# A change to a kernel

A Trainium2 kernel in raw Bass. Each change is traced through the code before it is run; then its result is given, and at the end why.

## The inputs

From the reference program:

~~~python
D_MODEL = 1024
BATCH = 1
SEQ = 256
DEPTH = 4
DEC_BATCH = 8
DEC_SEQ = 8
PAST_LEN = 2048
PAGE_SIZE = 128
N_MIXERS = 4
EPS = 1e-6
CHUNK = 128
D_A = D_MODEL
A_GROUPS = 8
A_GDIM = D_A // A_GROUPS
POOL_WINDOWS = (2, 4, 8, 16)
POOL_GROUPS = len(POOL_WINDOWS)
POOL_GDIM = D_MODEL // POOL_GROUPS
POOL_BUF = max(POOL_WINDOWS) - 1
D_C = D_MODEL
CONV_WIDTH = 31
CONV_BUF = CONV_WIDTH - 1
GDN_HEADS = 8
GDN_DK = 128
GDN_DV = 128
GDN_CONV = 4
GDN_BUF = GDN_CONV - 1
GDN_QKV = GDN_HEADS * (2 * GDN_DK + GDN_DV)
GDN_CHUNK = 64
D_FF = 2816
FFN_CONV = 3
FFN_BUF = FFN_CONV - 1
N_A = (DEPTH + 3) // 4
N_B = (DEPTH + 2) // 4
N_C = (DEPTH + 1) // 4
N_D = DEPTH // 4
kernel_name = 'hybrid_chunkmlp_pool_conformer_gdn_step'
F32 = jnp.float32
~~~

The reference program's inputs, by name, type and shape:

~~~text
x_prompt: float32 [1, 256, 1024]
x_sample: float32 [8, 8, 1024]
state_pool: float32 [1, 8, 15, 1024]
state_conv: float32 [1, 8, 30, 1024]
state_gdn_conv: float32 [1, 8, 3, 3072]
state_gdn_S: float32 [1, 8, 8, 128, 128]
state_ffn_conv: float32 [4, 8, 2, 2816]
norm_mix_g: float32 [4, 1024]
norm_ffn_g: float32 [4, 1024]
norm_final_g: float32 [1024]
a_w_in: float32 [1, 1024, 2048]
a_b_in: float32 [1, 2048]
a_ln_g: float32 [1, 1024]
a_ln_b: float32 [1, 1024]
a_w_s: float32 [1, 8, 128, 128]
a_b_s: float32 [1, 8, 128]
a_w_out: float32 [1, 1024, 1024]
b_w_grp: float32 [1, 4, 256, 256]
b_scale: float32 [1, 1024]
c_w_pw1: float32 [1, 1024, 2048]
c_b_pw1: float32 [1, 2048]
c_w_dw: float32 [1, 31, 1024]
c_b_dw: float32 [1, 1024]
c_ln_g: float32 [1, 1024]
c_ln_b: float32 [1, 1024]
c_w_pw2: float32 [1, 1024, 1024]
c_b_pw2: float32 [1, 1024]
d_w_qkv: float32 [1, 1024, 3072]
d_w_conv: float32 [1, 4, 3072]
d_w_ab: float32 [1, 1024, 16]
d_dt_bias: float32 [1, 8]
d_a_log: float32 [1, 8]
d_w_g: float32 [1, 1024, 1024]
d_o_norm_g: float32 [1, 128]
d_w_out: float32 [1, 1024, 1024]
f_w_up: float32 [4, 1024, 5632]
f_w_dw: float32 [4, 3, 2816]
f_b_dw: float32 [4, 2816]
f_w_down: float32 [4, 2816, 1024]
~~~

## The kernel

This version passes the check below. Parts that the changes do not touch are left out, as marked.

~~~python
from contextlib import ExitStack
import concourse.bass as bass
from concourse import mybir
F32 = mybir.dt.float32
F32R = mybir.dt.float32r
ACT = mybir.ActivationFunctionType
ALU = mybir.AluOpType
P = 128
D = 1024
KT = D // P
SEQ, NB, DEC = 256, 8, 8
NT = SEQ + NB * DEC
# ... lines 13 to 24 left out
CHUNK = 64
CHUNKS = SEQ // CHUNK
TW = 3 * P
# ... lines 28 to 70 left out
        self.eng, self.sem, self.n, self.off = eng, sem, 0, 0
# ... lines 72 to 85 left out
def trunk_kernel(nc, t, out, layers=DEPTH):
    ctx = ExitStack()
    with ctx:
        def sb(name, shape, dt=F32):
            return ctx.enter_context(nc.sbuf_tensor(name, shape, dt))
        def sem(name):
            return ctx.enter_context(nc.semaphore(name))
        bank = [ctx.enter_context(nc.psum_tensor(f"bank{i}", [P, 512], F32)) for i in range(8)]
# ... lines 94 to 101 left out
        Gf = nc.alloc_sbuf_tensor_at("Gf", [P, KT * NT], F32, offset=nc.sbuf_base - 4 * KT * NT)
        Gl = sb("Gl", [P, KT * NT], F32R)
        Gl_free = nc.alloc_sbuf_tensor_at("Gl_free", [P, KT * NT], F32, offset=nc.sbuf_base - 4 * KT * NT)
        Hh = sb("Hh", [P, FT * NT], F32R)
# ... lines 106 to 108 left out
        Hl = sb("Hl", [P, FT * NT], F32R)
        VT = nc.alloc_sbuf_tensor_at("VT", [P, KT * NT], F32, offset=nc.sbuf_base - 4 * FT * NT)
        Hl_spare = nc.alloc_sbuf_tensor_at("Hl_spare", [P, spare], F32, offset=nc.sbuf_base - 4 * spare)
        par = sb("par", [P, NCOL])
        R = sb("R", [P, NT])
        sd = sb("sd", [P, NT])
        ssq = sb("ssq", [P, NT])
        sq = [sb(f"sq{i}", [P, TW]) for i in range(2)]
        hbuf = [sb(f"hbuf{i}", [P, NT]) for i in range(2)]
        tmp = [sb(f"tmp{i}", [P, NT]) for i in range(2)]
        tmb = [sb(f"tmb{i}", [P, NT]) for i in range(2)]
        fpad = [sb(f"fpad{i}", [P, QW]) for i in range(2)]
        ftap = [sb(f"ftap{i}", [P, QW]) for i in range(2)]
        fsil = [sb(f"fsil{i}", [P, QW]) for i in range(2)]
        fst = sb("fst", [P, 24 * 24])
        fnew = sb("fnew", [P, 24 * 27])
        ones = sb("ones", [P, P])
        ident = sb("ident", [P, P])
        eps = sb("eps", [P, 1])
        spare1 = sb("spare1", [P, 1])
        M = sb("M", [P, ARENA])
        raw_full = [sem(f"raw_full{i}") for i in range(SLOTS)]
        hi_ready, lo_ready, unit_done = sem("hi_ready"), sem("lo_ready"), sem("unit_done")
        half_ready = sem("half_ready")
        evac = sem("psum_evacuated")
# ... lines 134 to 140 left out
        consts = sem("consts")
# ... lines 142 to 169 left out
        kq_ready, kb_ready, qe_ready, eg_ready = sem("kq_ready"), sem("kb_ready"), sem("qe_ready"), sem("eg_ready")
        diff_ready, decay_ready, kk_done, kv_turned = sem("diff_ready"), sem("decay_ready"), sem("kk_done"), sem("kv_turned")
        qt_ready = sem("qt_ready")
        kv_scaled, tt_ready, t_turned, t_ready = sem("kv_scaled"), sem("tt_ready"), sem("t_turned"), sem("t_ready")
# ... lines 174 to 179 stand in the diff
        vn_ready, ws_done, su_done, s_ready = sem("vn_ready"), sem("ws_done"), sem("su_done"), sem("s_ready")
        o_done, osq_ready, osum_done, osd_ready = sem("o_done"), sem("osq_ready"), sem("osum_done"), sem("osd_ready")
        end_std, end_inverse, end_spread = sem("end_std"), sem("end_inverse"), sem("end_spread")
        y_ready, y_stored, fout, stored = sem("y_ready"), sem("y_stored"), sem("fout"), sem("stored")
        def col(name, i=0):
            at = COL[name] + i if isinstance(i, int) else i + COL[name]
            return par[:, at:at + 1] if isinstance(at, int) else par[:, bass.ds(at, 1)]
        def tile_of(buf, m, width=NT):
            return buf[:, m * width:(m + 1) * width] if isinstance(m, int) else buf[:, bass.ds(m * width, width)]
# ... lines 189 to 246 left out
        dmask = place(6 * P + 2 * TW + NB)
        mlev = [dmask[:, i * P:(i + 1) * P] for i in range(6)]
        mstrict, mincl = dmask[:, 6 * P:6 * P + TW], dmask[:, 6 * P + TW:6 * P + 2 * TW]
        mseq = dmask[:, 6 * P + 2 * TW:]
        SS = two(NB * P)
        Sst = [sd[:, 0:P], sd[:, P:2 * P]]
        bx = two(NB * P)
        kh, kb, qh, vf, kdec = two(TW), two(TW), two(TW), two(TW), two(TW)
        LT, TT, kw = two(TW), two(TW), two(TW)
        WQ = two(2 * NT)
        VN = two(CHUNKS * P)
        VNs = [ssq[:, 0:P], ssq[:, P:2 * P]]
        vsT = two(2 * NB * DEC)
        cols = place(3 * 5 * HEADS)
# ... lines 261 to 269 stand in the diff
        LV = [[Gl_free[:, TW * i:TW * (i + 1)] for i in (x, 2 + x)]
              + [Gl_free[:, 4 * TW + 2 * P * i:4 * TW + 2 * P * (i + 1)] for i in (x, 2 + x)]
              + [Gf[:, 2 * NT + 2 * P * x:2 * NT + 2 * P * (x + 1)]] for x in range(2)]
        ftq = [stat[:, 0:QW], mixb[1][:, 0:QW]]
        AB, XG, G1, RW, RN = kh[0], kh[1], LT[0], LT[1], TT[0]
        gT, KD = TT[1], kw[0]
        rnc = kw[1][:, 0:48]
        d_out_banks = [bank[0], bank[1], bank[4], bank[5], bank[0], bank[1], bank[2], bank[3]]
        zeroed = [a[:, NT:TW] for a in (kh + vf)] + VN + [G1, RW, sq[0][:, NT:TW], sq[1][:, NT:TW]] \
            + [f[:, 0:3] for f in fpad]
        scr_g = nc.dram_tensor("scr_g", [HEADS, 2, NT], F32).ap()
        scr_n = nc.dram_tensor("scr_n", [2 * HEADS, NT], F32).ap()
        GDN_STORED = 18 + 1 + 2 * HEADS
        ZEROS = 9 + len(zeroed) + len(VNs)
        BETA, GC, KDEC, EG = 0, 32, 64, 96
# ... lines 285 to 290 stand in the diff
            return ap.rearrange("p (b t) -> p b t", b=NB)
        G_READY, RW_READY, RN_READY, ROWS_READY = 3, 4, 5, 6
        LN_READY, GT_READY, SQRT_READY, RW_READY_A, COLS_READY = 3, 4, 7, 9, 10
        PAIR_STEPS = 14
# ... lines 295 to 299 left out
        def _(sp):
            sp.dma_start(par[:, :], t["par"]).then_inc(par_in, 16)
            sp.dma_start(X[:, :], t["x"]).then_inc(x_in, 16)
            def load(name, l, b, k):
                u = b * 4 + (START[name, l] + k)
                if not isinstance(u, int) or u >= SLOTS:
# ... lines 306 to 463 left out
        def _(pool):
            pool.memset(ones[:, :], 1.0).then_inc(consts, 1)
            pool.memset(eps[:, :], EPS).then_inc(consts, 1)
            pool.memset(ident[:, :], 0.0).then_inc(consts, 1)
            pool.wait_ge(consts, 3)
            pool.affine_select(out=ident[:, :], in_=ident[:, :], compare_op=ALU.not_equal, fill=1.0,
                               base=0, pattern=[[-1, P]], channel_multiplier=1).then_inc(consts, 1)
            for i in range(2):
                pool.memset(fpad[i][:, :], 0.0).then_inc(consts, 1)
            def split_lo(u, k, w):
# ... lines 474 to 476 left out
                half = w // P // 2 * P
                pool.tensor_tensor(wlo[k][:, 0:half], raw[k][:, 0:half], whi[k][:, 0:half].bitcast(F32),
                                   ALU.subtract).then_inc(half_ready, 1)
                pool.tensor_tensor(wlo[k][:, half:w], raw[k][:, half:w], whi[k][:, half:w].bitcast(F32),
                                   ALU.subtract).then_inc(lo_ready, 1)
# ... lines 482 to 492 left out
            def product_pairs(m):
                p = product_slots(m)
                for j in range(0, ACTTAPS[m] - 1, 2):
                    pool.wait_ge(prod_ready, 5 * m + j + 2)
                    pool.tensor_tensor(p[j], p[j], p[j + 1], ALU.add).then_inc(prod_sums, 1)
            def product_sum(m):
# ... lines 499 to 501 left out
                pool.tensor_tensor(p[4], p[4], p[0], ALU.add).then_inc(prod_sums, 1)
# ... lines 503 to 505 left out
                pool.tensor_tensor(p[5], p[4], p[2], ALU.add).then_inc(prod_sums, 1)
            def last_product_sum():
                p, m = product_slots(KT - 1), KT - 1
                for n, (o, a, b) in enumerate(((0, 0, 2), (4, 4, 6), (1, 0, 4))):
                    pool.wait_ge(prod_sums, 4 * m + (2, 4, 6)[n])
                    pool.tensor_tensor(p[o], p[a], p[b], ALU.add).then_inc(prod_sums, 1)
                pool.wait_ge(conv_read, KT)
            def add_products(m):
# ... lines 514 to 516 left out
                pool.tensor_tensor(z, z, prod[m % 2][5], ALU.add).then_inc(prod_added, 1)
            def head_lo(h):
                for x in range(2):
                    pool.wait_ge(h_hi, h + (htile(3, False) + x + 1))
                    pool.tensor_tensor(tile_of(Hl, h + x), hbuf[x][:, :], tile_of(Hh, h + x).bitcast(F32),
                                       ALU.subtract).then_inc(h_ready, 1)
            def scaled_keys(b):
                for x in range(2):
                    if not (isinstance(b, int) and b == 0):
                        pool.wait_ge(tb_done, b * 10 + (x - 1))
                    pool.wait_ge(k_ready, b * 2 + (x + 1))
                    pool.tensor_tensor(kb[x][:, 0:NT], kh[x][:, 0:NT], beb[x], ALU.mult).then_inc(kb_ready, 1)
            def gdn_pair(b, last=False):
# ... lines 530 to 547 left out
                else:
                    scaled_keys(b + 1)
                    for x in range(2):
                        h = b * 2 + x
                        pool.wait_ge(nd_ready, h + 1)
                        pool.tensor_tensor(dec[x][:, 0:NT], mstrict[:, 0:NT], ndif[x], ALU.subtract).then_inc(diff_ready, 1)
                        pool.wait_ge(qt_ready, h + 1)
                        pool.tensor_tensor(deci[x], mincl[:, 0:NT], ndif[x], ALU.subtract).then_inc(diffi_ready, 1)
# ... lines 556 to 568 left out
            def pooling_bands(g):
# ... lines 570 to 596 left out
                pool.tensor_tensor(x[:, 0:P], x[:, 0:P], ident[:, :], ALU.subtract).then_inc(band_ready, 1)
                pool.tensor_tensor(y, y, ident[:, :], ALU.subtract).then_inc(band_ready, 1)
                G.wait()
                pool.tensor_tensor(n, n, ident[0:64, 0:64], ALU.subtract).then_inc(band_ready, 1)
# ... lines 601 to 618 left out
            for name, l, n, w in phases:
                u0, first = START[name, l], 0
                if name == "a_in":
# ... lines 622 to 625 left out
                    for ap, width in ((wsT, 128), (wbd, 64)):
                        v = ap.rearrange("p (g i) -> p g i", i=width)
                        pool.affine_select(out=v, in_=v, compare_op=ALU.is_ge, fill=0.0, base=0,
                                           pattern=[[0, KT], [1, width]], channel_multiplier=-1)\
                            .then_inc(consts, 1)
# ... lines 631 to 700 left out
                if name == "f_up" and l == 1 and l + 1 < layers:
                    pool.wait_ge(stored, 32)
                    if True:
                        pool.memset(zpad.rearrange("p (m c) -> p m c", c=CW)[:, :, 0:30], 0.0).then_inc(consts, 1)
        @block.tensor
        def _(pe):
# ... lines 707 to 726 left out
            def norm_stat(e):
                pe.wait_ge(ssq_ready, KT * (e + 1))
                if e == 0:
                    pe.wait_ge(consts, 1)
# ... lines 731 to 766 left out
            def turn_x(m):
# ... lines 768 to 773 left out
                nc.tensor.transpose(dst[0:64, 256:384], x[:, 256:320], ident[:, :]).then_inc(x_turned, 1)
# ... lines 775 to 788 left out
            def pool_tile(m):
                g, dst = m // 2, mixb[m % 2]
                B, C, px = bandr[g], band[g], pstT[:, m * P:(m + 1) * P]
# ... lines 792 to 817 left out
            def v_transposes(g):
# ... lines 819 to 824 left out
                nc.tensor.transpose(dst[0:64, 256:384], v[:, 256:320], ident[:, :]).then_inc(vT_done, 1)
# ... lines 826 to 843 left out
            pe.wait_ge(consts, 8)
# ... lines 845 to 932 left out
            if layers > 3:
# ... lines 934 to 945 left out
                def turn(dst, src, n=3, w=P):
                    for c in range(n):
                        ins = nc.tensor.transpose(dst[0:w, c * P:(c + 1) * P], src[:, c * w:(c + 1) * w], ident[:, :])
                    return ins
# ... lines 950 to 960 left out
                for k in range(16):
# ... lines 962 to 964 left out
                    if k == 5:
                        pe.wait_ge(consts, ZEROS)
                        pe.wait_ge(ab_v, G_READY)
                        turn(mixb[2], G1).then_inc(ab_t, 1)
# ... lines 969 to 974 left out
                    if k == 11:
                        pe.wait_ge(ab_v, RW_READY)
                        pe.wait_ge(ab_a, RW_READY_A)
                        turn(mixb[2], RW).then_inc(ab_t, 1)
                        pe.wait_ge(ab_v, RN_READY)
                        turn(mixb[0], rnc, w=16).then_inc(ab_t, 1)
                pe.wait_ge(ab_v, ROWS_READY)
                pe.wait_ge(ab_a, COLS_READY)
                for i in range(1, 6):
                    dst = mixb[2][:, (i - 1) * P:i * P] if i < 5 else mixb[0][:, 0:P]
                    nc.tensor.transpose(dst, mlev[i], ident[:, :]).then_inc(masks_turned, 1)
                pe.wait_ge(evac, u0 + 16)
                pe.wait_ge(qk_ready, 24)
                def gdn_pair(b):
# ... lines 989 to 994 stand in the diff
                            pe.wait_ge(ss_ready, b * 2 + (x - 1))
                        elif x == 1:
                            pe.wait_ge(masks_ready, 2)
                        pe.wait_ge(kb_ready, h + 1)
                        for c in T3:
                            nc.tensor.matmul(T(ba, c, (P, P, 64)[c]), T(kh[x], c), T(kb[x], c, (P, P, 64)[c]),
                                             start=True, stop=True)
                        pe.wait_ge(kq_ready, h + 1)
                        for c in T3:
                            ins = nc.tensor.matmul(T(bb, c, (P, P, 64)[c]), T(kh[x], c), T(qh[x], c, (P, P, 64)[c]),
                                                   start=True, stop=True)
                        ins.then_inc(kk_done, 1)
                        if not isinstance(b, int):
                            pe.wait_ge(osd_ready, b * 2 + (x - 1))
                            pe.wait_ge(og_ready, b * 2 + (x - 1))
                        turn(bc, kh[x])
                        pe.wait_ge(vf_ready, h + 1)
# ... lines 1012 to 1018 stand in the diff
                        else:
# ... lines 1020 to 1056 stand in the diff
                        pe.wait_ge(qt_ready, b * 2 + (x + 1))
                        for c in T3:
                            w = (P, P, 64)[c]
                            ins = nc.tensor.matmul(T(ba, c, w), T(kw[x], c), T(TT[x], c, w), start=True, stop=True)
                        ins.then_inc(w_done, 1)
                        nc.tensor.matmul(T(bb, 0), T(TT[x], 0), T(vp[x], 0), start=True, stop=True).then_inc(u_done, 1)
                    for x in range(2):
                        bc, bd = bank[4 * x + 2], bank[4 * x + 3]
                        pe.wait_ge(vn_ready, b * 8 + (x + 1))
                        nc.tensor.matmul(bc[:, 0:P], T(kdec[x], 0), T(VN[x], 0), start=True, stop=True).then_inc(su_done, 1)
                        nc.tensor.matmul(bd[:, 0:64], T(VN[x], 0), QT[x][:, 0:64], start=True, stop=True)
                    def samples_by_state(x):
                        h, ba = b * 2 + x, bank[4 * x]
# ... lines 1070 to 1078 left out
                    def turn_samples(x):
                        nc.tensor.transpose(bank[4 * x][0:64, P:2 * P], vsT[x][:, 64:128], ident[:, :]).then_inc(vs_turned, 1)
# ... lines 1081 to 1154 left out
        def _(act):
            def split_hi(u, full, k, w):
# ... lines 1157 to 1159 left out
                nc.scalar.activation(whi[k][:, 0:w], raw[k][:, 0:w], ACT.Copy).then_inc(hi_ready, 1)
# ... lines 1161 to 1172 left out
            def hidden_hi(t_, kt, i):
                act.wait_ge(h_mid, t_ + 1)
                separate(kt)
                nc.scalar.activation(tile_of(Hh, kt), hbuf[i][:, :], ACT.Copy).then_inc(h_hi, 1)
# ... lines 1177 to 1193 left out
            def history(j, i):
                nc.scalar.activation(in_pad(fpad[i], 2, 0, 2), tile_of(fst, j, 16).rearrange("p (b t) -> p b t", b=NB),
                                     ACT.Copy).then_inc(hist_ready, 1)
            def gate_hi(t_, kt, i):
                act.wait_ge(h_mid, t_ + 1)
                separate(kt)
                nc.scalar.activation(tile_of(Hh, kt), mixb[i][:, 0:NT], ACT.Copy).then_inc(h_hi, 1)
            def up_body(l, b, first=False, last=False):
                u0, h0 = START["f_up", l], htile(l, True)
                for i in range(2):
# ... lines 1204 to 1215 left out
                    nc.scalar.activation(new, tails(fpad[i], 2), ACT.Copy).then_inc(tail_ready, 1)
                    if not last:
                        history(j + 2, i)
            def down_body(l, b, last=False):
                u0 = START["f_down", l]
                for i in range(2):
# ... lines 1222 to 1226 left out
                    if l == 0 and 2 * b + i >= 2:
                        if 2 * b + i == KT - 2:
                            act.wait_ge(p_turned, 1)
                            for c in range(2):
                                nc.scalar.activation(pstT[:, 512 * c:512 * (c + 1)], acc[2 + c][0:120, :],
                                                     ACT.Copy).then_inc(pT_ready, 1)
                        x_columns(2 * b + i - 2)
            def x_columns(m):
                act.wait_ge(x_turned, m + 1)
                nc.scalar.activation(xT[m][:, 0:256], mixb[m % 2][:, 0:256], ACT.Copy)
                nc.scalar.activation(xT[m][0:64, 256:384], mixb[m % 2][0:64, 256:384], ACT.Copy).then_inc(xT_ready, 1)
# ... lines 1238 to 1262 left out
            act.wait_ge(consts, 2)
# ... lines 1264 to 1287 left out
            def mixed_hi(g):
                act.wait_ge(h_mid, g + 1)
                nc.scalar.activation(tile_of(Hh, g), hm[g % 4][:, :], ACT.Copy).then_inc(h_hi, 1)
# ... lines 1291 to 1318 left out
            if layers > 1:
# ... lines 1320 to 1327 left out
                def pooled_hi(m):
                    act.wait_ge(h_mid, htile(1, False) + m + 1)
                    nc.scalar.activation(tile_of(Hh, m), mixb[m % 2][:, 0:NT], ACT.Copy).then_inc(h_hi, 1)
# ... lines 1331 to 1342 left out
            if layers > 2:
                u0 = START["c_pw1", 2]
                for m in range(KT):
# ... lines 1346 to 1358 left out
                    nc.scalar.activation(rep[:, 0:32, :], overlapped(z), ACT.Copy).then_inc(rep_ready, 1)
# ... lines 1360 to 1385 left out
            if layers > 3:
# ... lines 1387 to 1393 left out
                def qk_history(n, st, i):
                    nc.scalar.activation(in_pad(fpad[i], 3, 0, 3), sampled(tile_of(fst, st, 24)),
                                         ACT.Copy).then_inc(qk_hist, 1)
                def qk_body(b, first=False, last=False):
                    for k in range(4):
# ... lines 1399 to 1414 left out
                        nc.scalar.activation(new, tails(fpad[i], 3), ACT.Copy).then_inc(qk_tail, 1)
# ... lines 1416 to 1427 left out
                def vg_half(b, x, last=False):
# ... lines 1429 to 1442 left out
                    nc.scalar.activation(new, tails(fpad[x], 3), ACT.Copy).then_inc(qk_tail, 1)
# ... lines 1444 to 1459 left out
                nc.scalar.activation(gT, mixb[2][:, 0:TW], ACT.Copy).then_inc(ab_a, 1)
                act.wait_ge(consts, ZEROS)
# ... lines 1462 to 1475 left out
                nc.scalar.activation(cols.rearrange("p (n f h) -> p n f h", n=3, f=5)[:, :, 0:4, :],
                                     mixb[2][:, 0:TW].rearrange("p (n f h) -> p n f h", n=3, f=4)[:, :, :, 0:HEADS],
                                     ACT.Copy).then_inc(ab_a, 1)
# ... lines 1479 to 1489 left out
                def values(b):
                    for x in range(2):
                        separate(b)
                        nc.scalar.activation(vf[x][:, 0:NT], tile_of(VT, b * 2 + x), ACT.Copy).then_inc(vf_ready, 1)
# ... lines 1494 to 1497 left out
                nc.scalar.activation(dmask[:, P:5 * P], mixb[2][:, :], ACT.Copy).then_inc(masks_ready, 1)
                nc.scalar.activation(mlev[5], mixb[0][:, 0:P], ACT.Copy).then_inc(masks_ready, 1)
                decays(0)
                def gdn_pair(b, last=False):
                    for x in range(2):
# ... lines 1503 to 1506 left out
                        for c in range(3):
                            k_ = h + (c * 5 * HEADS + C_BETA)
                            sc = cols[:, k_:k_ + 1] if isinstance(h, int) else cols[:, bass.ds(k_, 1)]
                            ins = nc.scalar.activation(vp[x][:, c * P:(c + 1) * P], bank[4 * x + 3][:, c * P:(c + 1) * P],
                                                       ACT.Copy, scale=sc)
# ... lines 1512 to 1523 stand in the diff
                            .then_inc(w_ready, 1)
                    if last:
                        for k in range(2, 4):
                            split_hi(START["d_out", 3] + k, 16 * ((START["d_out", 3] + k) // 4 + 1), k, UNIT)
                    else:
                        for x in range(2):
# ... lines 1530 to 1532 left out
                            for c in range(3):
                                a, z = c * P, min((c + 1) * P, NT)
                                k_ = h + (c * 5 * HEADS + C_GC)
                                sc = cols[:, k_:k_ + 1] if isinstance(h, int) else cols[:, bass.ds(k_, 1)]
# ... lines 1537 to 1540 left out
                    if not (isinstance(b, int) and b == 0):
                        for x in range(2):
                            hidden_hi(b * 2 + (htile(3, False) + x - 2), b * 2 + (x - 2), x)
                    for x in range(2):
                        act.wait_ge(o_done, b * 2 + (x + 1))
                        nc.scalar.activation(sq[x][:, 0:NT], bank[4 * x + 3][:, 0:NT], ACT.Square).then_inc(osq_ready, 1)
# ... lines 1547 to 1566 left out
        def _(dve):
            S = Steps(dve, dve_steps)
            vec = nc.vector
            def hidden_lo(t_, kt, i):
                dve.wait_ge(h_hi, t_ + 1)
                vec.tensor_tensor(tile_of(Hl, kt), hbuf[i][:, :], tile_of(Hh, kt).bitcast(F32),
                                  ALU.subtract).then_inc(h_ready, 1)
            def residual(e, m, i, first, run=ssq):
                if e < NORMS and e != 2:
                    dve.wait_ge(g_hi, m + (e * KT + 1))
                    vec.scalar_tensor_tensor(out=tile_of(Gl, m), in0=tile_of(X, m), scalar=col("gain", m + e * KT),
                                             in1=tile_of(Gh, m).bitcast(F32), op0=ALU.mult,
                                             op1=ALU.subtract).then_inc(g_ready, 1)
# ... lines 1580 to 1584 left out
                else:
                    dve.wait_ge(ssq_ready, m + e * KT)
                    end = isinstance(m, int) and m == KT - 1
                    vec.tensor_tensor((ssq if end else run)[:, 0:NT], run[:, 0:NT], sq[i][:, 0:NT],
                                      ALU.add).then_inc(ssq_ready, 1)
# ... lines 1590 to 1593 left out
            def gate_lo(t_, kt, i):
                dve.wait_ge(h_hi, t_ + 1)
                vec.tensor_tensor(tile_of(Hl, kt), mixb[i][:, 0:NT], tile_of(Hh, kt).bitcast(F32),
                                  ALU.subtract).then_inc(h_ready, 1)
            def up_front(l, j, u, i):
# ... lines 1599 to 1612 left out
                vec.scalar_tensor_tensor(out=ft[:, 0:n], in0=fp[:, 2:n + 2], scalar=col("f", w + 2),
                                         in1=ft[:, 0:n], op0=ALU.mult, op1=ALU.add).then_inc(tap_ready, 1)
# ... lines 1615 to 1636 left out
            def down_body(l, b, first=False):
                u0 = START["f_down", l]
                for i in range(2):
                    m = b * 2 + i
                    dve.wait_ge(unit_done, b * 8 + (u0 + 4 * i + 4))
                    vec.tensor_tensor(tile_of(X, m), acc[i][:, 0:NT], tile_of(X, m), ALU.add).then_inc(evac, 4)
# ... lines 1643 to 1657 left out
            def out_phase(name, l, add, banks=acc * 2):
                u0, run = START[name, l], mixb[2] if name == "d_out" else stat
                for m in range(KT):
                    dve.wait_ge(unit_done, u0 + m + 1)
                    add(m, banks[m][:, 0:NT], tile_of(X, m)).then_inc(evac, 1)
# ... lines 1663 to 1678 left out
            def v_centre(m):
                z = tile_of(V3, m)
                vec.scalar_tensor_tensor(out=z, in0=stat[:, 0:NT], scalar=-1.0 / D, in1=z,
                                         op0=ALU.mult, op1=ALU.add).then_inc(vcentred, 1)
            def mix_gate(g):
# ... lines 1684 to 1690 left out
                vec.tensor_tensor(sample(t_), sample(src),
                                  bs[:, 0:DEC].rearrange("p (n t) -> p n t", n=1).to_broadcast([P, NB, DEC]),
                                  ALU.add).then_inc(mix_read, 1)
# ... lines 1694 to 1697 left out
            def mixed_lo(g):
                dve.wait_ge(h_hi, g + 1)
                vec.tensor_tensor(tile_of(Hl, g), hm[g % 4][:, :], tile_of(Hh, g).bitcast(F32),
                                  ALU.subtract).then_inc(h_ready, 1)
            def v_sum(m):
# ... lines 1703 to 1706 left out
                vec.tensor_tensor(ssq[:, :] if m == KT - 1 else run, tile_of(V3, 0) if m == 1 else run, tile_of(V3, m),
                                  ALU.add).then_inc(v_sums, 1)
            def v_square_sum(m):
# ... lines 1710 to 1713 left out
                vec.tensor_tensor(ssq[:, :] if m == 3 else run, vsq[0][:, 0:NT] if m == 1 else run, vsq[m][:, 0:NT],
                                  ALU.add).then_inc(vsq_read, 2 if m == 1 else 1)
# ... lines 1716 to 1753 left out
            if layers > 1:
# ... lines 1755 to 1759 left out
                for g in range(4):
                    B, C = band[g], bandr[g]
                    vec.tensor_scalar(C[:, BAND0:BAND1], B[:, BAND0:BAND1], rcol[:, 0:1], None, ALU.mult).then_inc(band_scaled, 1)
                    vec.tensor_scalar(C[:, BAND1:BANDN], B[:, BAND1:BANDN], rcol[:, 1:2], None, ALU.mult).then_inc(band_scaled, 1)
# ... lines 1764 to 1766 left out
                def pooled_lo(m):
                    dve.wait_ge(h_hi, h0 + m + 1)
                    vec.tensor_tensor(tile_of(Hl, m), mixb[m % 2][:, 0:NT], tile_of(Hh, m).bitcast(F32),
                                      ALU.subtract).then_inc(h_ready, 1)
# ... lines 1771 to 1774 left out
                for m in range(KT):
                    x = tile_of(X, m)
                    dve.wait_ge(grp_done if m % 2 == 0 else unit_done, m // 2 + 1 + m % 2 * u0)
                    vec.scalar_tensor_tensor(out=x, in0=acc[m % 4][:, 0:NT], scalar=col("b_scale", m), in1=x,
                                             op0=ALU.mult, op1=ALU.add).then_inc(grp_evac if m % 2 == 0 else evac, 1)
# ... lines 1780 to 1783 left out
            if layers > 2:
# ... lines 1785 to 1787 left out
                dve.wait_ge(consts, 9)
# ... lines 1789 to 1796 left out
                def glu(m):
# ... lines 1798 to 1802 left out
                    vec.scalar_tensor_tensor(out=z[:, 30:at], in0=prompt(tmp[i]), scalar=col("c_b1", m * 2),
                                             in1=prompt(acc[1]), op0=ALU.add, op1=ALU.mult).then_inc(evac, 1)
                    vec.scalar_tensor_tensor(out=zs[:, :, 30:38], in0=sample(tmp[i]), scalar=col("c_b1", m * 2),
                                             in1=sample(acc[1]), op0=ALU.add, op1=ALU.mult).then_inc(z_ready, 1)
# ... lines 1807 to 1851 left out
                for m in range(KT):
                    z = tile_of(Z3, m)
                    vec.scalar_tensor_tensor(out=z, in0=acc[2][:, 0:NT], scalar=-1.0 / D, in1=z,
                                             op0=ALU.mult, op1=ALU.add).then_inc(centred, 1)
# ... lines 1856 to 1864 left out
                out_phase("c_pw2", 2, lambda m, ps, x: vec.scalar_tensor_tensor(
                    out=x, in0=ps, scalar=col("c_b2", m), in1=x, op0=ALU.add, op1=ALU.add))
                ffn(2)
            if layers > 3:
                dve.wait_ge(stored, 16 * 18)
                for ap in zeroed:
                    vec.memset(ap, 0.0).then_inc(consts, 1)
                S.mark(vec.memset(dc[:, 1:2], P * EPS))
                factor(std_ready, 7)
                for ap in VNs:
                    vec.memset(ap, 0.0).then_inc(consts, 1)
                dve.wait_ge(consts, ZEROS)
                dve.wait_ge(gdn_in, 32)
                dve.wait_ge(unit_done, START["d_ab", 3] + 4)
                vec.tensor_tensor(AB[:, 0:NT], acc[3][:, 0:NT], R[:, :], ALU.mult).then_inc(evac, 4)
                dve.wait_ge(evac, START["d_ab", 3] + 4)
                vec.tensor_scalar(XG[:, 0:NT], AB[:, 0:NT], col("d_dt"), None, ALU.add).then_inc(ab_v, 1)
                dve.wait_ge(ab_v, 1)
                vec.scalar_tensor_tensor(out=KD[:, 0:NT], in0=XG[:, 0:NT], scalar=-1.0, in1=XG[:, 0:NT],
                                         op0=ALU.mult, op1=ALU.max).then_inc(ab_v, 1)
                def qk_front(u, n, k, i, st):
# ... lines 1886 to 1894 left out
                    for c in range(1, 4):
                        S.wait()
                        ins = vec.scalar_tensor_tensor(out=ft, in0=fp[:, c:w + c], scalar=col("d_cw", st * 4 + c),
                                                       in1=ft, op0=ALU.mult, op1=ALU.add)
# ... lines 1899 to 1959 left out
                def differences(b, x, dst, mask):
# ... lines 1961 to 1963 left out
                    for c in range(3):
                        a, z = c * P, min((c + 1) * P, NT)
                        k_ = h + (c * 5 * HEADS + C_GC)
                        sc = cols[:, k_:k_ + 1] if isinstance(h, int) else cols[:, bass.ds(k_, 1)]
                        ins = vec.scalar_tensor_tensor(out=dst[x][:, a:z], in0=gcb[x][:, a:z], scalar=sc, in1=mask[:, a:z],
                                                       op0=ALU.subtract, op1=ALU.min)
# ... lines 1970 to 1972 left out
                def head_invert(h, x, i):
                    dve.wait_ge(osd_ready, h + (x + 1))
                    q = sq[x][:, NT // 4 * i:NT // 4 * (i + 1)]
                    S.mark(vec.reciprocal(q, q))
                def head_scale(h, x):
                    S.wait()
# ... lines 1979 to 1984 stand in the diff
                for dst, mask in ((dec, mstrict), (deci, mincl)):
                    for x in range(2):
                        differences(0, x, dst, mask)
                def gdn_pair(b, last=False):
                    later = not (isinstance(b, int) and b == 0)
                    for x in range(2):
                        h, (ba, bb, bc, bd) = b * 2 + x, bank[4 * x:4 * x + 4]
# ... lines 1992 to 1995 left out
                        S.mark(vec.tensor_tensor(tile3(Bm[x]), tile3(LT[x]), bcast(mlev[0], 3, P), ALU.mult))
                        S.wait()
                        vec.tensor_tensor(tile3(TT[x]), bcast(ident[:, :], 3, P), tile3(Bm[x]), ALU.subtract)\
                            .then_inc(tt_ready, 1)
                    for x in range(2):
                        h, (ba, bb, bc, bd) = b * 2 + x, bank[4 * x:4 * x + 4]
                        dve.wait_ge(kv_turned, h + 1)
                        for dst, src, name in ((kw[x], bc, C_BEG), (kdec[x], bc, C_KDEC)):
                            ins = vec.tensor_tensor(tile3(dst), tile3(src[:, 0:TW]), column(name, h).to_broadcast([P, 3, P]),
                                                    ALU.mult)
                            if name == C_KDEC:
                                ins.then_inc(kv_scaled, 1)
# ... lines 2008 to 2026 stand in the diff
                        if lev < 2:
                            dve.wait_ge(decay_ready, b * 4 + (lev + 3))
                            vec.tensor_tensor(QT[lev], bank[4 * lev + 1][:, 0:NT], deci[lev], ALU.mult).then_inc(qt_ready, 1)
                    for c in range(CHUNKS):
                        r = c % 2 * CHUNK
                        for x in range(2):
# ... lines 2033 to 2036 left out
                            vec.tensor_copy(VN[x][r:r + CHUNK, c * P:(c + 1) * P],
                                            bank[4 * x + 1][r:r + CHUNK, c * P:(c + 1) * P]).then_inc(vn_ready, 1)
                        if c == 0 and later:
                            dve.wait_ge(stored, b * 64 + 16 * 18)
                        if c == 3:
                            dve.wait_ge(vs_turned, b * 2 + 2)
                            vec.tensor_copy(VNs[1][0:64, :], bank[4][0:64, P:2 * P]).then_inc(vns_ready, 1)
                        for x in range(2):
                            bc = bank[4 * x + 2]
# ... lines 2046 to 2048 left out
                            else:
                                at = c * CHUNK + CHUNK - 1
                                dve.wait_ge(s_ready, b * 8 + (2 * (c - 1) + x + 1))
                                vec.scalar_tensor_tensor(out=Sst[x], in0=Sst[x], scalar=eg[x][:, at:at + 1], in1=bc[:, 0:P],
                                                         op0=ALU.mult, op1=ALU.add).then_inc(s_ready, 1)
# ... lines 2054 to 2058 left out
                        if c in (0, 2):
                            x = c // 2
                            dve.wait_ge(sv_done, b * 2 + (x + 1))
                            vec.tensor_copy(vsT[x], bank[4 * x][:, 0:P]).then_inc(vs_ready, 1)
                        if c == 2:
                            dve.wait_ge(vs_turned, b * 2 + 1)
                            vec.tensor_copy(VNs[0][0:64, :], bank[0][0:64, P:2 * P]).then_inc(vns_ready, 1)
# ... lines 2066 to 2169 left out
    lev = [((j // (2 * s) == q // (2 * s)) & (j % (2 * s) >= s) & (q % (2 * s) < s)) for s in (2, 4, 8, 16, 32)]
    lev = [(j // 2 == q // 2) & (j < q)] + lev
# ... lines 2172 to 2189 left out
        return np.ascontiguousarray(a).reshape(shape).astype(np.float32, copy=False)
# ... lines 2191 to 2219 left out
~~~

## The check

Each version is built for the chip and then run in the instruction-level simulator with its race detector on. The run must end, and the outputs must be finite and agree with the reference within bounds. A version can fail by a data race, a semaphore race, a deadlock, NaN or inf, wrong values, a read of memory that it has not written, or a refusal by the build. The simulator fills memory that was never written with NaN and refuses most reads of bytes that still belong to an earlier tile. The race detector takes semaphore waits and drains, with what follows from them, as order. Queue order serves between TensorE's matmuls and transposes, except in the row-tile case below; on another engine it does not order a compute instruction's write after an earlier compute instruction's read, whatever the distance. It also counts as data races, when nothing orders them, two engines on one PSUM bank and 32-partition quadrant, reads included; two matmuls from different row tiles of one tiling mode into one bank and quadrant; and two Pool instructions in which different Q7 cores both read or both write the same 16 partitions, the cores being counted from each operand's start partition. A wait on an engine's compute instruction covers its earlier compute instructions. Most reads of SBUF or PSUM bytes last written under another tensor's name are refused, padding included.

## Change 1, to the kernel above

~~~diff
--- before.py
+++ after.py
@@ -174,6 +174,7 @@
         masks_turned, masks_ready = sem("masks_turned"), sem("masks_ready")
         l_ready, lv_ready, bt_done, tm_ready = sem("l_ready"), sem("lv_ready"), sem("bt_done"), sem("tm_ready")
         lt_done, b_ready, tb_done, inv_ready = sem("lt_done"), sem("b_ready"), sem("tb_done"), sem("inv_ready")
+        inv_top, fold_ready = sem("inv_top"), sem("fold_ready")
         w_done, u_done, w_ready = sem("w_done"), sem("u_done"), sem("w_ready")
         sv_done, vs_ready, vs_turned, vns_ready = sem("sv_done"), sem("vs_ready"), sem("vs_turned"), sem("vns_ready")
         vx_ready, sdec_ready, sx_done, ss_ready = sem("vx_ready"), sem("sdec_ready"), sem("sx_done"), sem("ss_ready")
@@ -261,9 +262,11 @@
         dc = place(8)
         rqb, rkb, gcb = ([raw[2 + x][:, NT * i:NT * (i + 1)] for x in range(2)] for i in range(3))
         beb = [a[:, :] for a in tmp]
-        Tm = [bx[x][:, 0:TW] for x in range(2)]
+        Tc = [bx[x][:, 0:TW] for x in range(2)]
         VX = bx
         Bm, vp = kb, qh
+        Bc = [kb[x][:, 0:3 * CHUNK] for x in range(2)]
+        fold = Gf[:, 2 * NT + 4 * P:2 * NT + 4 * P + CHUNK]
         dec, QT, eg = fsil, [a[:, 0:NT] for a in ftap], tmb
         deci = [a[:, 3:3 + NT] for a in fpad]
         ndif = [Gf[:, 0:NT], Gf[:, NT:2 * NT]]
@@ -285,6 +288,12 @@
         C_BETA, C_GC, C_KDEC, C_EG, C_BEG = (HEADS * i for i in range(5))
         def tile3(ap):
             return ap.rearrange("p (n t) -> p n t", n=3)
+        def half(ap, n, i):
+            return ap[CHUNK * i:CHUNK * (i + 1), 0:n * P].rearrange("p (n t) -> p n t", n=n)[:, :, CHUNK * i:CHUNK * (i + 1)]
+        def twice(ap, n):
+            return ap[:, 0:n * CHUNK].rearrange("p (n d t) -> p n d t", n=n, d=1).to_broadcast([P, n, 2, CHUNK])
+        def pairs(ap, n):
+            return ap[:, 0:n * P].rearrange("p (n d t) -> p n d t", n=n, d=2)
         def bcast(ap, n, w):
             return ap.rearrange("p (n t) -> p n t", n=1).to_broadcast([P, n, w])
         def sampled(ap, n=DEC):
@@ -989,6 +998,8 @@
                     T3 = range(3)
                     def T(ap, c, w=P):
                         return ap[:, c * P:c * P + w]
+                    def C(ap, c):
+                        return ap[:, c * CHUNK:(c + 1) * CHUNK]
                     for x in range(2):
                         h, (ba, bb, bc, bd) = b * 2 + x, bank[4 * x:4 * x + 4]
                         if not isinstance(b, int):
@@ -1012,7 +1023,11 @@
                         turn(bd, vf[x]).then_inc(kv_turned, 1)
                     for x in range(2):
                         pe.wait_ge(tt_ready, b * 2 + (x + 1))
-                        turn(bank[4 * x], TT[x]).then_inc(t_turned, 1)
+                        if isinstance(b, int):
+                            pe.wait_ge(fold_ready, 1)
+                        for c in T3:
+                            ins = nc.tensor.matmul(C(bank[4 * x], c), T(TT[x], c), fold, start=True, stop=True)
+                        ins.then_inc(t_turned, 1)
                     def below(lev, x):
                         if lev == 0:
                             pe.wait_ge(t_ready, b * 2 + (x + 1))
@@ -1020,37 +1035,42 @@
                             pe.wait_ge(tm_ready, b * 8 + (2 * (lev - 1) + x + 1))
                         pe.wait_ge(lv_ready, b * 10 + (2 * lev + x + 1))
                         for c in range(3 if lev < 2 else 2):
-                            ins = nc.tensor.matmul(T(bank[4 * x], c), T(LV[x][lev], c), T(Tm[x], c), start=True, stop=True)
+                            ins = nc.tensor.matmul(C(bank[4 * x], c), T(LV[x][lev], c), T(Tc[x], c, CHUNK), start=True, stop=True)
                         ins.then_inc(lt_done, 1)
+                    def inverse_read(lev, x):
+                        pe.wait_ge(inv_ready, b * 10 + (2 * (lev - 1) + x + 1))
+                        pe.wait_ge(inv_top, b * 8 + (2 * (lev - 1) + x + 1))
                     def change(lev, x):
                         pe.wait_ge(b_ready, b * 10 + (2 * lev + x + 1))
                         if lev == 0:
                             pe.wait_ge(vp_ready, b * 2 + (x + 1))
                         else:
-                            pe.wait_ge(inv_ready, b * 10 + (2 * (lev - 1) + x + 1))
+                            inverse_read(lev, x)
                         for c in range(3 if lev < 2 else 2):
-                            ins = nc.tensor.matmul(T(bank[4 * x + 3], c), T(TT[x], c), T(Bm[x], c), start=True, stop=True)
+                            ins = nc.tensor.matmul(C(bank[4 * x + 3], c), T(TT[x], c), C(Bc[x], c), start=True, stop=True)
                         ins.then_inc(bt_done, 1)
-                    def change_turned(lev, x):
+                    def back(lev, x):
                         if lev == 0:
                             pe.wait_ge(kv_scaled, b * 2 + (x + 1))
-                        if lev == 4:
-                            pe.wait_ge(b_ready, b * 10 + (2 * lev + x + 1))
-                            pe.wait_ge(inv_ready, b * 10 + (2 * (lev - 1) + x + 1))
                         for c in range(3 if lev < 2 else 2):
+                            ins = nc.tensor.transpose(T(bank[4 * x + 2], c), T(Tc[x], c), ident[:, :])
+                        ins.then_inc(tb_done, 1)
+                    def last_change_turned(x):
+                        pe.wait_ge(b_ready, b * 10 + (8 + x + 1))
+                        inverse_read(4, x)
+                        for c in range(2):
                             ins = nc.tensor.matmul(T(bank[4 * x + 2], c), T(Bm[x], c), T(TT[x], c), start=True, stop=True)
                         ins.then_inc(tb_done, 1)
                     for lev in range(5):
-                        below(lev, 0)
-                        if lev > 0:
-                            change_turned(lev - 1, 1)
-                        below(lev, 1)
-                        if lev < 4:
-                            change(lev, 0)
-                        change_turned(lev, 0)
-                        if lev < 4:
-                            change(lev, 1)
-                    change_turned(4, 1)
+                        for x in range(2):
+                            below(lev, x)
+                            if lev > 0:
+                                back(lev - 1, x)
+                        for x in range(2):
+                            if lev < 4:
+                                change(lev, x)
+                            else:
+                                last_change_turned(x)
                     for x in range(2):
                         ba, bb, bc, bd = bank[4 * x:4 * x + 4]
                         pe.wait_ge(inv_ready, b * 10 + (9 + x))
@@ -1512,12 +1532,19 @@
                         ins.then_inc(vp_ready, 1)
                     for x in range(2):
                         act.wait_ge(t_turned, b * 2 + (x + 1))
-                        nc.scalar.activation(Tm[x], bank[4 * x][:, 0:TW], ACT.Copy).then_inc(t_ready, 1)
+                        nc.scalar.activation(pairs(Tc[x], 3), twice(bank[4 * x], 3), ACT.Copy).then_inc(t_ready, 1)
                     for lev in range(5):
-                        w = (3 if lev < 2 else 2) * P
+                        w = (3 if lev < 2 else 2) * CHUNK
+                        n = 3 if lev < 3 else 2
                         for x in range(2):
                             act.wait_ge(lt_done, b * 10 + (2 * lev + x + 1))
-                            nc.scalar.activation(Bm[x][:, 0:w], bank[4 * x][:, 0:w], ACT.Copy).then_inc(b_ready, 1)
+                            if lev < 4:
+                                nc.scalar.activation(Bc[x][:, 0:w], bank[4 * x][:, 0:w], ACT.Copy).then_inc(b_ready, 1)
+                            else:
+                                nc.scalar.activation(pairs(Bm[x], 2), twice(bank[4 * x], 2), ACT.Copy).then_inc(b_ready, 1)
+                            if lev > 0:
+                                act.wait_ge(tb_done, b * 10 + (2 * (lev - 1) + x + 1))
+                                nc.scalar.activation(half(TT[x], n, 0), half(bank[4 * x + 2], n, 0), ACT.Copy).then_inc(inv_top, 1)
                     for x in range(2):
                         act.wait_ge(w_done, b * 2 + (x + 1))
                         nc.scalar.activation(WQ[x][:, NT:2 * NT], bank[4 * x][:, 0:NT], ACT.Copy, scale=-1.0)\
@@ -1979,6 +2006,7 @@
                     dve.wait_ge(og_ready, h + (x + 1))
                     vec.tensor_tensor(hbuf[x][:, :], hbuf[x][:, :], sq[x][:, 0:NT], ALU.mult).then_inc(h_mid, 1)
                 S.wait()
+                vec.tensor_tensor(fold, ident[:, 0:CHUNK], ident[:, CHUNK:P], ALU.add).then_inc(fold_ready, 1)
                 keys(0, 0)
                 keys(0, 1)
                 queries(0)
@@ -2008,19 +2036,26 @@
                             else:
                                 S.mark(ins)
                     for lev in range(5):
-                        w = (3 if lev < 2 else 2) * P
+                        k = 3 if lev < 2 else 2
+                        n = 3 if lev < 3 else 2
+                        for x in range(2):
+                            if lev > 0:
+                                dve.wait_ge(tb_done, b * 10 + (2 * (lev - 1) + x + 1))
+                                vec.tensor_copy(half(TT[x], n, 1), half(bank[4 * x + 2], n, 1)).then_inc(inv_ready, 1)
                         for x in range(2):
                             if lev < 4:
                                 dve.wait_ge(bt_done, b * 8 + (2 * lev + x + 1))
-                                vec.tensor_tensor(Tm[x][:, 0:w], Tm[x][:, 0:w], bank[4 * x + 3][:, 0:w], ALU.subtract)\
+                                vec.tensor_tensor(pairs(Tc[x], k), pairs(Tc[x], k), twice(bank[4 * x + 3], k), ALU.subtract)\
                                     .then_inc(tm_ready, 1)
-                            if later and x == 1 and lev < 4:
-                                head_invert(b * 2 - 2, lev // 2, 2 * (lev % 2))
-                            dve.wait_ge(tb_done, b * 10 + (2 * lev + x + 1))
-                            vec.tensor_tensor(TT[x][:, 0:w], TT[x][:, 0:w], bank[4 * x + 2][:, 0:w], ALU.subtract)\
-                                .then_inc(inv_ready, 1)
-                        if later and 2 <= lev < 4:
-                            head_invert(b * 2 - 2, lev - 2, 1)
+                            else:
+                                dve.wait_ge(tb_done, b * 10 + (8 + x + 1))
+                                vec.tensor_tensor(half(TT[x], 2, 0), half(TT[x], 2, 0), half(bank[4 * x + 2], 2, 0), ALU.subtract)
+                                vec.tensor_tensor(half(TT[x], 2, 1), half(TT[x], 2, 1), half(bank[4 * x + 2], 2, 1), ALU.subtract)\
+                                    .then_inc(inv_ready, 1)
+                        if later and lev < 4:
+                            head_invert(b * 2 - 2, lev // 2, 2 * (lev % 2))
+                        if later and lev < 2:
+                            head_invert(b * 2 - 2, lev, 1)
                         if lev == 4 and not last:
                             keys(b + 1, 0)
                             keys(b + 1, 1)
~~~

### Trace

1. Hunks in order.
 - Semaphores `inv_top` and `fold_ready` are added.
 - `Tm` becomes `Tc` (same bytes of `bx`). `Bc` is columns 0..191 of `kb`. `fold` is `Gf` columns 1152..1215.
 - Helpers `half`, `twice` and `pairs` are added.
 - PE: helper `C` has 64-column pitch. The first turn of `TT` becomes a product with `fold`. `below` and `change` are 64 wide. `back` transposes `Tc` into bank 4x+2. `last_change_turned` serves level 4, and the level loop is reordered.
 - ACT: it expands into `Tc`, copies `Bc`, expands `Bm` at level 4, and copies the top half of `TT` (`inv_top`).
 - DVE: it writes `fold`, copies the bottom half of `TT`, updates `Tc` through a broadcast, subtracts in two halves at level 4, and moves the `head_invert` calls.

2. Does `fold` overlap another view? NT = 320, so `ndif` takes `Gf` 0..639 and the `LV` pieces take 640..895 and 896..1151. `fold` starts at 1152 and ends at 1216, below KT*NT = 2560. It is written and read as `Gf`, so the name agrees. Both `ident` inputs start at partition 0. Other uses of `Gf` in left-out lines are not visible.

3. Is the write of `fold` after PE's last reads of those bytes as `Gh`? The last projections' DVE evacuations stand in left-out lines. The printed `d_ab` evacuation multiplies the bank by `R` on DVE after `unit_done`. The write stands after the projection phase, behind `S.wait()`. No printed line shows an unordered read, but the exact last wait is unseen. On the reader side, `pe.wait_ge(fold_ready, 1)` runs when `b` is an int. Pair 0 is treated as an int in the code, and later pairs follow it on PE's queue.

4. Algebra of the start. `fold[p,j]` is 1 where p % 64 = j. The product gives out[i,j] = TT[j,i] + TT[64+j,i]. `TT` is identity minus a masked `Bm` that stays inside 64-blocks, so only the row's own block contributes. The compact transpose results, and `twice` writes it to both halves of each 128 columns of `Tc`. `below` reads the first 64 columns as moving operand with a full K of 128. `LV` acts within blocks, so the compact form holds. `change` gives TTᵀ·Bc, 64 wide, and the subtraction duplicates it. The recurrence is the old one.

5. Does `back` put the right quarter where it is read? The transpose has out[d*64+t, i] = Tc[i, d*64+t], with both d equal. `half(...,0)` takes rows 0..63, columns 0..63, and `half(...,1)` takes rows 64..127, columns 64..127. Those are the two diagonal blocks. The off-diagonal quarters of `TT` keep the zeros from `ident - Bm`. For level 4, `Bm` expanded gives out[d*64+t, j] = sum over j's block, and again only diagonal quarters are subtracted. The numbers close.

6. Block counts. `back(lev-1)` writes three blocks when lev-1 < 2, that is lev < 3. ACT and DVE use `n = 3 if lev < 3 else 2`: lev 1 and 2 copy three, lev 3 and 4 copy two. `Tc` updates use k = 3 for lev 0 and 1, matching `change`. No unwritten bank column is read: `Bc` w = 192 or 128 equals what `below` wrote. In block 2, rows 64..127 are produced by the same full-width products, so nothing there is unwritten.

7. Semaphore counts, pair b.
 - `tb_done`: back(0..3) gives 8, the last two give 10. Pool's `b * 10 + (x - 1)` for the next pair means 9+x of this one, which is the level-4 increment for x.
 - `inv_ready`: copies at lev 1..4 give 1..8, the final subtractions 9 and 10. The later wait `9 + x` matches.
 - `inv_top`: 8 per pair, waited as 2(lev-1)+x+1; lev 4, x=1 gives 8.
 - `bt_done` and `tm_ready` stay at 8.
 - Each has one incrementing engine, so no wait can be met by a foreign increment.

8. Can the new order lock? First trip: below(0,0) and below(0,1) need `t_ready`; ACT then gives `b_ready` 1, 2; change(0,·) gives `bt_done` 1, 2; DVE gives `tm_ready` 1, 2. At level 1, below(1,0) and back(0,0) run, then below(1,1) and back(0,1). ACT takes `lt_done` 3, `tb_done` 1, `lt_done` 4, `tb_done` 2 in PE's order. DVE takes `tb_done` 1, 2, then `bt_done` 3, which needs both copies, already issued. Middle levels repeat this. At level 4, DVE copies after `tb_done` 7, 8, which frees `last_change_turned`, which raises 9, 10. No cycle.

9. `head_invert` moves: quarters 0 and 2 stay by level, and quarter 1 now runs at lev 0 and 1 instead of 2 and 3. Thus `osd_ready` for x=1 is needed at lev 1, not lev 2. ACT's printed tree loop holds no production of it, so it cannot lie between those levels on ACT. The same six quarters are inverted.

10. SBUF hazards.
 - `Tc` in place at lev: DVE waits `bt_done(lev)`, behind below(lev,x), which waited `tm_ready(lev-1,x)`. The same wait covers back(lev-1), earlier on PE.
 - `Bc` rewrite at lev waits `lt_done(lev)`, behind change(lev-1).
 - First `Bc` over `Bm`: DVE's read is closed by `tt_ready`, then `t_turned`, `t_ready`, `lt_done`.
 - `TT` halves: the writers wait `tb_done(lev-1)`, behind change(lev-1) that read `TT`. The two engines write disjoint partitions.
 - At level 4, DVE reads the ACT-written half. The chain is `inv_top`, then `inverse_read(4, x)`, then `tb_done`, and DVE's own half goes through `inv_ready`.
 - `VX` shares `bx`; its first write is unseen, though back(3) lies before the `tb_done` of level 4.

11. PSUM hazards.
 - Bank 4x+2: ACT reads partitions 0..63 and DVE 64..127 at once. The Trainium skill's PSUM page places collisions per bank and 32-partition quadrant, so these do not meet.
 - PE's next write there follows `inverse_read` in the preceding `change`; the first follows `kv_scaled`, which closes DVE's reads of the turned keys.
 - Bank 4x: below(lev) follows change(lev-1), which waited `b_ready`. The later `w_done` product follows `inv_ready` 9+x, itself after the level-4 `b_ready`.
 - Bank 4x+3: `vp_ready` guards the first write, and `tm_ready` via `below` guards the rest.

12. Legality. `pairs` and `twice` have three free dimensions, partition in dim 0 with one row step. DVE reads at most one PSUM tensor per instruction. The 64-partition operands start at 0 or 64 on both sides. Local `half` in Pool's `split_lo` and `C` elsewhere are separate scopes. Two semaphores are added to an unseen total.

13. Weighing: no printed line gives a failure. The riskiest new access is the pair of simultaneous reads of bank 4x+2 followed by PE's rewrite, closed by the two waits in `inverse_read`. The remaining doubt is the placement of `fold` over `Gh` against left-out lines. The forecast is a pass.

Verdict before the run: it passes the check (chance of passing: 83 in 100).

### Result

The version passed the check. It also gave the right result on a Trainium2 chip.

## Why change 1 passed

A near version was refused by the build:

~~~text
AssertionError: ran out of SBUF while allocating tensor M (dt.float32[128, 10976]); need 43904B, have 43676B (base=185668, top=229344)
  line 2245, in kernel: trunk_kernel(nc, args, outs)
  line 130, in trunk_kernel: M = sb("M", [P, ARENA])
  line 90, in sb: return ctx.enter_context(nc.sbuf_tensor(name, shape, dt))
~~~

From that version to this one (the hunks that bear on the fault; 8 others are left out):

~~~diff
--- before.py
+++ after.py
@@ -125,5 +125,4 @@
         ones = sb("ones", [P, P])
         ident = sb("ident", [P, P])
-        fold = sb("fold", [P, CHUNK])
         eps = sb("eps", [P, 1])
         spare1 = sb("spare1", [P, 1])
@@ -176,5 +175,5 @@
         l_ready, lv_ready, bt_done, tm_ready = sem("l_ready"), sem("lv_ready"), sem("bt_done"), sem("tm_ready")
         lt_done, b_ready, tb_done, inv_ready = sem("lt_done"), sem("b_ready"), sem("tb_done"), sem("inv_ready")
-        inv_top = sem("inv_top")
+        inv_top, fold_ready = sem("inv_top"), sem("fold_ready")
         w_done, u_done, w_ready = sem("w_done"), sem("u_done"), sem("w_ready")
         sv_done, vs_ready, vs_turned, vns_ready = sem("sv_done"), sem("vs_ready"), sem("vs_turned"), sem("vns_ready")
@@ -264,8 +263,9 @@
         rqb, rkb, gcb = ([raw[2 + x][:, NT * i:NT * (i + 1)] for x in range(2)] for i in range(3))
         beb = [a[:, :] for a in tmp]
-        Tc = [bx[x][:, 0:3 * CHUNK] for x in range(2)]
+        Tc = [bx[x][:, 0:TW] for x in range(2)]
         VX = bx
         Bm, vp = kb, qh
         Bc = [kb[x][:, 0:3 * CHUNK] for x in range(2)]
+        fold = Gf[:, 2 * NT + 4 * P:2 * NT + 4 * P + CHUNK]
         dec, QT, eg = fsil, [a[:, 0:NT] for a in ftap], tmb
         deci = [a[:, 3:3 + NT] for a in fpad]
@@ -284,5 +284,5 @@
         scr_n = nc.dram_tensor("scr_n", [2 * HEADS, NT], F32).ap()
         GDN_STORED = 18 + 1 + 2 * HEADS
-        ZEROS = 10 + len(zeroed) + len(VNs)
+        ZEROS = 9 + len(zeroed) + len(VNs)
         BETA, GC, KDEC, EG = 0, 32, 64, 96
         C_BETA, C_GC, C_KDEC, C_EG, C_BEG = (HEADS * i for i in range(5))
@@ -1022,6 +1024,8 @@
                     for x in range(2):
                         pe.wait_ge(tt_ready, b * 2 + (x + 1))
+                        if isinstance(b, int):
+                            pe.wait_ge(fold_ready, 1)
                         for c in T3:
-                            ins = nc.tensor.matmul(C(bank[4 * x], c), T(TT[x], c), fold[:, :], start=True, stop=True)
+                            ins = nc.tensor.matmul(C(bank[4 * x], c), T(TT[x], c), fold, start=True, stop=True)
                         ins.then_inc(t_turned, 1)
                     def below(lev, x):
@@ -1894,5 +1901,4 @@
                 for ap in VNs:
                     vec.memset(ap, 0.0).then_inc(consts, 1)
-                vec.tensor_tensor(fold[:, :], ident[:, 0:CHUNK], ident[:, CHUNK:P], ALU.add).then_inc(consts, 1)
                 dve.wait_ge(consts, ZEROS)
                 dve.wait_ge(gdn_in, 32)
@@ -2001,4 +2007,5 @@
                     vec.tensor_tensor(hbuf[x][:, :], hbuf[x][:, :], sq[x][:, 0:NT], ALU.mult).then_inc(h_mid, 1)
                 S.wait()
+                vec.tensor_tensor(fold, ident[:, 0:CHUNK], ident[:, CHUNK:P], ALU.add).then_inc(fold_ready, 1)
                 keys(0, 0)
                 keys(0, 1)
~~~

The compact inverse needs a constant `fold` of 64 fp32 columns per partition, 256 bytes. The near version allocated it with `fold = sb("fold", [P, CHUNK])` ahead of `M`. Its build stopped at `M`: "need 43904B, have 43676B", a shortfall of 228 bytes. 43904 is 10976 × 4, the size of `M` alone; without the 256 bytes of `fold`, 43932 bytes remain and `M` fits. The rule comes from the message: the tensors must fit below `top=229344`.

This version takes no new space. `fold = Gf[:, 2 * NT + 4 * P:2 * NT + 4 * P + CHUNK]` is columns 1152 to 1215 of a view that already exists, just past the last `LV` piece, which ends at 1152. Since those bytes serve other uses earlier, the write moved down behind `S.wait()` in the recurrence's prologue and received its own semaphore; `pe.wait_ge(fold_ready, 1)` holds the first product until it lands, and the constant in `ZEROS` goes from 10 to 9, since the write no longer counts on `consts`.

The near run ended in the build, so it shows nothing about its other differing lines, such as the compact `Tc = [bx[x][:, 0:3 * CHUNK] for x in range(2)]`; their effect is not run.

The trace in hindsight. The forecast was right. Step 2 decided it: `fold` lies in columns 1152 to 1215 of `Gf`, clear of `ndif` (0 to 639) and of the `LV` pieces ending at 1152. The trace never notes that this placement is also what avoids a new SBUF allocation, the one risk the near version shows. Steps 7, 8, 10 and 11 recount correctly: 10 increments each of `inv_ready` and `tb_done`, 8 of `inv_top`.

Step 9 is right too: quarter 1 moves from levels 2 and 3 to levels 0 and 1, so `osd_ready` for x=1 is first needed at level 1, and the same six quarters are inverted. 

Step 3 rested on left-out lines; the pass settles that doubt about `Gh` under the checker.

To carry over. When a change adds a small constant to a kernel whose SBUF is nearly full, check whether it is a new allocation or a view of existing bytes, and for a view check its column range against its neighbours, when it is written and which wait its reader has.
